# A change to a kernel

A Trainium2 kernel in Tile. Each change is traced through the code before it is run; then its result is given, and at the end why.

## The inputs

From the reference program:

~~~python
D_MODEL = 1024
BATCH = 1
SEQ = 256
DEPTH = 2
GRID_W = 64
CTX_LEN = 256
NORM_EPS = 1e-6
FFN_DIM = 4 * D_MODEL
HEAD_DIM = 64
RWKV_DIM = D_MODEL // 2
RWKV_HEADS = RWKV_DIM // HEAD_DIM
DECAY_LORA = 64
AAA_LORA = 64
GATE_LORA = 128
RWKV_COLS = 3 * RWKV_DIM + DECAY_LORA + AAA_LORA + GATE_LORA
RWKV_GN_EPS = 64e-5
DIFF_V = 2 * HEAD_DIM
DIFF_HEADS = (D_MODEL // 2) // DIFF_V
DIFF_QK = DIFF_HEADS * 2 * HEAD_DIM
DIFF_COLS = 2 * DIFF_QK + DIFF_HEADS * DIFF_V
HYB_IN = RWKV_COLS + DIFF_COLS
MIX_WIDTH = RWKV_DIM + DIFF_HEADS * DIFF_V
Q_BLOCK = 128
ROPE_BASE = 10000.0
ROPE_AXIS = HEAD_DIM // 2
D_INNER = 2 * D_MODEL
SSD_HEAD_DIM = 64
SSD_HEADS = D_INNER // SSD_HEAD_DIM
SSD_GROUPS = 8
SSD_HPG = SSD_HEADS // SSD_GROUPS
D_STATE = 128
CONV_W = 5
CONV_DIM = D_INNER + 2 * SSD_GROUPS * D_STATE
SSD_IN = D_INNER + CONV_DIM + SSD_HEADS
CHUNK = 128
N_EVEN = (DEPTH + 1) // 2
N_ODD = DEPTH // 2
kernel_name = "hybrid_rwkv7_diffattn_ssd_dit"
~~~

The reference program's inputs, by name, type and shape:

~~~text
x: float32 [1, 256, 1024]
c: float32 [1, 1024]
ctx: float32 [1, 256, 1024]
c_ctx: float32 [1024]
ada_w: float32 [2, 1024, 6144]
ada_b: float32 [2, 6144]
norm1_g: float32 [2, 1024]
norm2_g: float32 [2, 1024]
mlp_w1: float32 [2, 1024, 4096]
mlp_w2: float32 [2, 4096, 1024]
hy_w_in: float32 [1, 1024, 3328]
hy_w_out: float32 [1, 1024, 1024]
rwkv_mu: float32 [1, 1792]
rwkv_w0: float32 [1, 2, 512]
rwkv_w_up: float32 [1, 2, 64, 512]
rwkv_a0: float32 [1, 2, 512]
rwkv_a_up: float32 [1, 2, 64, 512]
rwkv_g_up: float32 [1, 128, 512]
rwkv_k_k: float32 [1, 512]
rwkv_k_a: float32 [1, 512]
rwkv_r_k: float32 [1, 8, 64]
rwkv_ln_w: float32 [1, 512]
rwkv_ln_b: float32 [1, 512]
diff_lq1: float32 [1, 64]
diff_lk1: float32 [1, 64]
diff_lq2: float32 [1, 64]
diff_lk2: float32 [1, 64]
diff_subln_g: float32 [1, 128]
ssd_w_in: float32 [1, 1024, 6176]
ssd_conv_w: float32 [1, 5, 4096]
ssd_conv_b: float32 [1, 4096]
ssd_dt_bias: float32 [1, 2, 32]
ssd_a_log: float32 [1, 2, 32]
ssd_d: float32 [1, 32]
ssd_norm_g: float32 [1, 2048]
ssd_w_out: float32 [1, 2048, 1024]
norm_f_g: float32 [1024]
~~~

## The kernel

This version passes the check below. Parts that the changes do not touch are left out, as marked.

~~~python
from contextlib import ExitStack
from itertools import chain, islice
import concourse.bass as bass
import concourse.tile as tile
from concourse import mybir
F32 = mybir.dt.float32
F32R = mybir.dt.float32r
I32 = mybir.dt.int32
AF = mybir.ActivationFunctionType
ALU = mybir.AluOpType
AX = mybir.AxisListType
PSUM = bass.MemoryType.PSUM
DRAM = bass.MemoryType.DRAM
ADD, SUB, MUL, MIN, MAX = ALU.add, ALU.subtract, ALU.mult, ALU.min, ALU.max
D = 1024
T = 256
NT = 512
EPS = 1e-6
GN_EPS = 64e-5
LAM0 = 0.8 - 0.6
NEG_E = -0.6065306597126334
PK = {}
# ... lines 23 to 30 left out
NPK = _o
def _cols(spec):
    d, o = {}, 0
    for n, w in spec:
        d[n] = (o, w)
        o += w
    return d, o
CT, NCT = _cols((("id", 128), ("ones", 128), ("bones", 128), ("mf", 128), ("mb", 128), ("cm", 256)))
CA, NCA = _cols((("perm", 128), ("cos", 256), ("sin", 256)))
CS, NCS = _cols((("trif", 128), ("trib", 128), ("strf", 128), ("strb", 128)))
def build(ctx: ExitStack, tc, xT, cT, pk_d, ct_d, ca_d, cs_d, lora_d, gup_d, cb_d, ada_w, adaT, w_in, w_out, w1, w2,
# ... lines 42 to 44 left out
    def dump(name, ap):
        if dbg is not None and name in dbg:
            nc.sync.dma_start(out=dbg[name], in_=ap)
    const = ctx.enter_context(tc.tile_pool(name="const", bufs=1))
    main = ctx.enter_context(tc.tile_pool(name="main", bufs=1))
    gen = ctx.enter_context(tc.tile_pool(name="gen", bufs=2))
    cm = ExitStack()
    mid = cm.enter_context(tc.tile_pool(name="mid", bufs=1, side="right"))
    dram = ctx.enter_context(tc.tile_pool(name="dram", bufs=1, space=DRAM))
    def ps_pools(stack, *bufs, names=("mm", "g", "ch")):
        for n, b in zip(names, bufs):
            PS[n] = stack.enter_context(tc.tile_pool(name=f"ps_{n}", bufs=b, space=PSUM, reuse_waits="tile"))
    PS = {}
    def mm(o, l, r, start=True, stop=True):
        pe.matmul(o, lhsT=l, rhs=r, start=start, stop=stop)
    def tt(o, a, b, op):
        dve.tensor_tensor(o, a, b, op)
    def ts(o, a, s1, op0, s2=None, op1=None):
        if op1 is None:
            dve.tensor_scalar(o, a, s1, None, op0)
        else:
            dve.tensor_scalar(o, a, s1, s2, op0, op1)
    def stt(o, a, s, b, op0, op1):
        dve.scalar_tensor_tensor(o, a, s, b, op0, op1)
    def actf(o, i, f, scale=1.0, bias=0.0, **kw):
        act.activation(out=o, in_=i, func=f, scale=scale, bias=bias, **kw)
    def psm(shape, name="mm"):
        return PS["mm"].tile(shape, F32, name=name, tag="mm")
    def psg(shape, name="g"):
        return PS["g"].tile(shape, F32, name=name, tag="g")
    def psc(shape, name="ch"):
        return PS["ch"].tile(shape, F32, name=name, tag="ch")
    pk = const.tile([128, NPK], F32, name="pk")
    nc.sync.dma_start(out=pk, in_=pk_d)
    ct = const.tile([128, 256], F32, name="ct")
    nc.sync.dma_start(out=ct, in_=ct_d[:, 0:256])
    def PV(n):
        o, w = PK[n]
        return pk[:, o:o + w]
    ident, ones = ct[:, 0:128], ct[:, 128:256]
    def rsqrt(x, scale, eps, n, tag):
        y, xh, t = (gen.tile([128, n], F32, name="nw_" + k, tag=tag + k) for k in "yxt")
# ... lines 87 to 89 left out
        for _ in range(3):
# ... lines 91 to 100 left out
    def w_raw_tile(shape):
        return wpool.tile(shape, F32, name="wraw", tag="raw", bufs=3)
    def w_raw(view, shape, q=nc.sync):
        r = w_raw_tile(shape)
        q.dma_start(out=r, in_=view)
        return r
    def w_split(raw, shape, eng=dve, cp=False):
        h = wpool.tile(shape, F32R, name="wh", tag="wh", bufs=3)
        l = wpool.tile(shape, F32R, name="wl", tag="wl", bufs=3)
        if cp:
            pool.tensor_copy(h, raw)
        else:
            actf(h, raw, AF.Copy)
        eng.tensor_tensor(l, raw, h.bitcast(F32), SUB)
        return h, l
    def kview(w):
        return w.rearrange("(p j) n -> p j n", j=8)
    def fview(w):
        return w.rearrange("(j p) n -> p j n", p=128)
    def w_tiles(view, c0, n, eng=dve, npool=0, ncp=0):
        for b in range(0, n, 128):
            w = min(128, n - b)
            yield w_split(w_raw(view[:, :, c0 + b:c0 + b + w], [128, 8, w]), [128, 8, w],
                          pool if b < 128 * npool else eng, b < 128 * ncp)
    def gemm(ps, wt, rh, rl, n0, n1, k0=0, start=True, stop=True):
        h, l = wt
        for k in range(8):
            st, sp = start and k == 0, stop and k == 7
            mm(ps, h[:, k], rh[:, k0 + k, n0:n1], st, False)
            mm(ps, h[:, k], rl[:, k0 + k, n0:n1], False, False)
            mm(ps, l[:, k], rh[:, k0 + k, n0:n1], False, sp)
    csil = const.tile([128, 8, 32], F32, name="csil")
    cth = const.tile([128, 16], F32, name="cth")
# ... lines 134 to 137 left out
    mods = [const.tile([128, 6, 2, 8], F32, name=f"mods{l}") for l in range(2)]
    def ada(jobs, alloc, w, ahead=3, q=None):
        tiles = [(l, m, j, c) for l, m in jobs for j in range(8) for c in range(0, D, w)]
        raws = []
        n = w // 8
        def load():
            if tiles:
                l, m, j, c = tiles.pop(0)
                r = alloc([128, w], "araw")
                (nc.sync if q is None else q).dma_start(
                    out=r, in_=ada_w.rearrange("(p j) n -> p j n", j=8)[:, j, m * D + c:m * D + c + w])
                raws.append(r)
        for _ in range(ahead):
            load()
        for l, m in jobs:
            bank = psc([128, 512], "adaps")
            ps, pm = bank[:, 0:256].rearrange("p (a f) -> p a f", a=2), bank[:, 256:272].rearrange("p (j s) -> p j s", s=2)
            for j in range(8):
                for c in range(0, 128, n):
                    r = raws.pop(0).rearrange("p (f j) -> p j f", j=8)
                    for g in range(4):
                        mm(ps[32 * g:32 * g + 32, :, c:c + n], csil[:, j], r[:, g::4], j == 0 and c == 0, j == 7 and c + n == 128)
                    load()
                yield
            row = gen.tile([128, 2, 128], F32, name="adarow", tag="adarow", bufs=1)
            actf(row, ps, AF.Copy)
            for a in range(2):
                mm(pm[:, 4 * a:4 * a + 4], row[:, a], ident.rearrange("p (g e) -> p g e", e=32)[:, :, 0:2])
            o = PK["adab"][0] + l * 48 + m * 8
            bias = pk[:, o:o + 8].unsqueeze(1).to_broadcast([128, 2, 8])
            tt(mods[l][:, m], pm.rearrange("p j s -> p s j"), bias, ADD)
            yield
    def ada_rows(jobs, p, bufs, ahead, q, W):
        cb = p.tile([128, 2, D], F32, name="cb")
# ... lines 172 to 182 left out
        def load():
            if tiles:
                m, j, c = tiles.pop(0)
                raws.append(p.tile([128, W], F32, name="arow", tag="arow", bufs=bufs))
                q.dma_start(out=raws[-1], in_=adaT[m][:, j, c:c + W])
        for _ in range(ahead):
            load()
        yield
        for l, m, ns in jobs:
            sums = gen.tile([128, 2, 8, n], F32, name="asum", tag="asum", bufs=1)
# ... lines 193 to 204 left out
            tt(o, sums[:, 0:ns, :, 0], pk[:, b:b + 8].unsqueeze(1).to_broadcast([128, ns, 8]), ADD)
    def run(*gs):
        while True:
            for g, n in gs:
                for _ in range(n):
                    if next(g, g) is g and g is gs[0][0]:
                        return
    def norm_acc(p, n):
        return [p.tile([128, T], F32, name=f"acc{n}"), None, 0]
    def norm_add(acc, x):
        a, _, n = acc
        acc[2] += 1
        if n == 0:
            actf(a, x, AF.Square)
        else:
            sq = gen.tile([128, T], F32, name="sq", tag="sq" if n < 7 else "nap", bufs=2)
            actf(sq, x, AF.Square)
            if n < 7:
                tt(a, a, sq, ADD)
            else:
                acc[1] = sq
    def norm_rstd(acc):
        ps = psg([128, 2], "nps")
        for i, a in enumerate(acc[0:2]):
            for q in range(2):
                mm(ps[:, q:q + 1], a[:, q * 128:q * 128 + 128], ones[:, 0:1], i == 0 and q == 0, i == 1 and q == 1)
        r = rsqrt(ps, 1.0 / D, EPS, 2, "nr")
        pb = psg([128, T], "npb")
        for q in range(2):
            mm(pb[:, q * 128:q * 128 + 128], r[:, q:q + 1].to_broadcast([128, 128]), ident)
        return pb
    def norm(x, accs, l, gname, m_sh, m_sc, hh, hl, ss, eng=dve):
        g = PV(gname)[:, l * 8:l * 8 + 8]
        pbs, gs = {}, {}
        for s in ss:
            pbs[s] = norm_rstd(accs[s])
            gs[s] = gen.tile([128, 8], F32, name="gs", tag="gs", bufs=2)
            stt(gs[s], mods[l][:, m_sc, s], 1.0, g, ADD, MUL)
        for j in range(8):
            yield
            for s in ss:
                c = slice(s * T, s * T + T)
                t = gen.tile([128, T], F32, name="nap", tag="nap", bufs=2)
                stt(t, x[s][:, j], gs[s][:, j:j + 1], pbs[s], MUL, MUL)
                sh = mods[l][:, m_sh, s, j:j + 1]
                actf(hh[:, j, c], t, AF.Identity, bias=sh)
                eng.scalar_tensor_tensor(hl[:, j, c], t, sh, hh[:, j, c].bitcast(F32), ADD, SUB)
    def halloc():
        hh = main.tile([128, 8, NT], F32R, name="hh", tag="hh")
        hl = main.tile([128, 8, NT], F32R, name="hl", tag="hl")
        return hh, hl
    def residual(ps, x, l, m, j, accs=None, dst=None, ss=None):
        dst = dst or x
        for i, s in enumerate(ss or range(len(x))):
            stt(dst[s][:, j], ps[:, i * T:i * T + T], mods[l][:, m, s, j:j + 1], x[s][:, j], MUL, ADD)
            if accs is not None:
                norm_add(accs[s], dst[s][:, j])
    E2 = [slice(0, 64), slice(64, 128)]
    Q = lambda d, b: slice(64 * d + 32 * b, 64 * d + 32 * b + 32)
    with ExitStack() as c1:
# ... lines 265 to 267 left out
        reg = c1.enter_context(tc.tile_pool(name="reg", bufs=1))
        cr = reg.tile([128, NCT - 256], F32, name="cr")
        def CV(n):
            o, w = CT[n]
            return cr[:, o - 256:o - 256 + w]
        def r4(shape, name):
            return reg.tile(shape, F32, name=name, tag="r4", bufs=6)
        wv = kview(w_in)
        todo, ready = [], []
        def w_unit():
            w_ahead(3)
            return ready.pop(0)
        def w_ahead(n):
            while todo and len(ready) < n:
                v, c, k, eng = todo.pop(0)
                r, h, l = (reg.tile([128, 4, 128], dt, name=nm, tag=nm, bufs=b)
                           for nm, dt, b in (("rw", F32, 3), ("rh", F32R, 3), ("rl", F32R, 3)))
                nc.sync.dma_start(out=r, in_=v[:, k:k + 4, c:c + 128])
                actf(h, r, AF.Copy)
                eng.tensor_tensor(l, r, h.bitcast(F32), SUB)
                ready.append((h, l))
        def unit(ps, ah, al, k0, start, stop, c=slice(0, NT), wt=None):
            h, l = wt or w_unit()
            for k in range(4):
                mm(ps, h[:, k], ah[:, k0 + k, c], start and k == 0, False)
                mm(ps, h[:, k], al[:, k0 + k, c], False, False)
                mm(ps, l[:, k], ah[:, k0 + k, c], False, stop and k == 3)
        def in_half(ps, i):
            unit(ps, hh, hl, 4 * i, i == 0, i == 1)
        def enqueue(v, cols, ks=(0, 4), engs=(pool,)):
            todo.extend((v, c, k, engs[i % len(engs)]) for i, c in enumerate(cols) for k in ks)
        for k in (0, 4):
            enqueue(wv, [1536, 512], (k,), (dve,))
        enqueue(wv, [0, 1024], (0, 4), (dve,))
        for hp in range(1, 4):
            enqueue(wv, [512 + 128 * hp, 128 * hp, 1024 + 128 * hp], (0, 4), (dve,))
        enqueue(wv, [1664], (0, 4), (dve,))
        for hd in range(4):
            enqueue(wv, [1792 + 512 * i + 128 * hd for i in range(3)])
        def split(src, hi, lo):
            actf(hi, src, AF.Copy)
            tt(lo, src, hi.bitcast(F32), SUB)
        with tc.tile_pool(name="x0", bufs=1) as xp:
            x0 = [xp.tile([128, 8, T], F32, name=f"x0{s}") for s in range(2)]
            nc.sync.dma_start(out=x0[0], in_=xT)
            nc.sync.dma_start(out=x0[1], in_=cT)
            i = iter(range(16))
            araw = lambda sh, n: r4(sh, n) if next(i) % 3 else xp.tile(sh, F32, name=n, tag="araw", bufs=3)
            run((ada([(0, 0), (0, 1)], araw, D), 1))
            w_ahead(3)
            hh, hl = halloc()
            gs = {}
            for s in range(2):
                acc = norm_acc(xp, s)
                for j in range(8):
                    norm_add(acc, x0[s][:, j])
                pb = norm_rstd(acc)
                for j in range(8):
                    tt(x0[s][:, j], x0[s][:, j], pb, MUL)
                gs[s] = gen.tile([128, 8], F32, name="gs", tag="gs", bufs=2)
                stt(gs[s], mods[0][:, 1, s], 1.0, PV("n1")[:, 0:8], ADD, MUL)
            for j in range(8):
                for s in range(2):
                    c = slice(s * T, s * T + T)
                    t = gen.tile([128, T], F32, name="nap", tag="nap", bufs=2)
                    m_ = gs[s][:, j:j + 1], mods[0][:, 0, s, j:j + 1]
                    actf(hh[:, j, c], x0[s][:, j], AF.Identity, scale=m_[0], bias=m_[1])
                    ts(t, x0[s][:, j], m_[0], MUL, m_[1], ADD)
                    tt(hl[:, j, c], t, hh[:, j, c].bitcast(F32), SUB)
        dump("mods0", mods[0][:, 0:2])
        dump("hh", hh.bitcast(F32))
        dump("hl", hl.bitcast(F32))
        mixd = dram.tile([128, 8, NT], F32, name="mixd")
        bond = [dram.tile([128, 4, T], F32, name=f"bond{i}") for i in range(2)]
        gated = dram.tile([128, 4, NT], F32, name="gated")
        vtd = dram.tile([NT, 512], F32, name="vtd")
        ard = dram.tile([128, 2, 4, 512], F32, name="ard")
        bkd = dram.tile([128, 4, 1024], F32, name="bkd")
        scr = [[dram.tile([128, 1024], F32, name=f"{n}scr{i}") for n in "LZY"] for i in range(2)]
        def ar_tile(p, name):
            return p.tile([128, 2, 4, 4, 2, 64], F32, name="AR", tag=name)
        def bk_tile(p, name):
            return p.tile([128, 4, 4, 4, 64], F32, name="BK", tag=name)
        R1, R0 = dict(AR=ar_tile(mid, "ar"), BK=bk_tile(mid, "bk")), {}
        for i, R in enumerate((R0, R1)):
            R["PC"] = reg.tile([128, 2, 4, 4], F32, name=f"PC{i}")
            R["TT"] = reg.tile([128, 4, 8, 64], F32, name=f"TT{i}")
        def rwkv_T(R, s, eng):
            L_, Z_, Y_ = scr[s]
            TT = R["TT"]
# ... lines 358 to 365 left out
            Z = r4([128, 32, 32], "Z")
# ... lines 367 to 370 left out
            for q in range(31):
                n, m = 31 - q, q + 1
                tb = reg.tile([128, 256], F32, name="tb", tag="tb", bufs=1)
# ... lines 374 to 382 left out
            ZX = r4([128, 4, 8, 32], "ZX")
# ... lines 384 to 414 left out
        ca = reg.tile([128, NCA], F32, name="ca")
        nc.sync.dma_start(out=ca, in_=ca_d)
        with tc.tile_pool(name="prep", bufs=1) as pp:
            def ring(name, shape, bufs):
                return pp.tile(shape, F32, name=name, tag=name, bufs=bufs)
            lora = pp.tile([128, 1024], F32, name="lora")
            nc.sync.dma_start(out=lora, in_=lora_d)
            gup = pp.tile([128, 512], F32, name="gup")
            nc.sync.dma_start(out=gup, in_=gup_d)
            sm = pp.tile([128, 60], F32, name="sm")
            w0h, a0h, kkh, kah, ka1, rkh = sm[:, 0:8], sm[:, 8:16], sm[:, 16:20], sm[:, 20:24], sm[:, 24:28], sm[:, 28:32]
            mu1, muh = sm[:, 32:46], sm[:, 46:60]
            ts(mu1, PV("mu"), -1.0, MUL, 1.0, ADD)
            ts(muh, PV("mu"), 0.5, MUL)
            ts(w0h, PV("w0"), 0.5, MUL)
            ts(a0h, PV("a0"), 0.5, MUL)
            ts(kkh, PV("kk"), 0.5, MUL)
            ts(kah, PV("ka"), 0.5, MUL)
            ts(ka1, PV("ka"), -0.5, MUL, 1.0, ADD)
            ts(rkh, PV("rk"), 0.5, MUL)
            wda = pp.tile([128, NT], F32, name="wda")
            sg = pp.tile([128, NT], F32, name="sg")
            e1s = [pp.tile([128, 2, 4, 66], F32, name=f"e1{i}") for i in range(2)]
# ... lines 438 to 441 left out
            rot = [0]
            def bank():
                rot[0] += 1
                return PS["x"].tile([128, NT], F32, name="inps", tag="x") if rot[0] % 3 == 0 else psm([128, NT], "inps")
            def shiftmix(n, o, ps=None):
                if ps is None:
                    ps = bank()
                    in_half(ps, 0)
                    yield
                    in_half(ps, 1)
                p3 = lambda a: a.rearrange("p (s t) -> p s t", s=2)
                actf(o, ps, AF.Identity, scale=mu1[:, n:n + 1])
                for i, j in ((slice(0, T - 1), slice(1, T)), (slice(1, T), slice(0, T - 1))):
                    stt(p3(o)[:, :, j], p3(ps)[:, :, i], muh[:, n:n + 1], p3(o)[:, :, j], MUL, ADD)
            def kk_norm(hp, k):
                sq = ring("smq", [128, NT], 2)
                actf(sq, k, AF.Square, scale=PV("kk")[:, hp:hp + 1])
                nps = psg([128, 4, 2], "kkps")
                for q in range(4):
                    mm(nps[:, q], sq[:, q * 128:q * 128 + 128], CV("bones")[:, 0:128:64])
                yield
                rn = rsqrt(nps.rearrange("p q e -> p (q e)"), 1.0, 1e-12, 8, "kn")
                kb = psg([128, NT], "kkb")
                for q in range(4):
                    for e in range(2):
                        mm(kb[E2[e], q * 128:q * 128 + 128], rn[:, 2 * q + e:2 * q + e + 1].to_broadcast([128, 64]),
                           ident)
                kk2 = ring("kk2", [128, NT], 2)
                stt(kk2, k, kkh[:, hp:hp + 1], kb, MUL, MUL)
                kks.append(kk2)
                yield
            def v_tok(hp, v):
                vp = psg([128, 4, 128], "vp")
                for q in range(4):
                    pe.transpose(vp[:, q], v[:, q * 128:q * 128 + 128], ident)
                vt = ring("vtk", [128, 4, 128], 2)
                actf(vt, vp, AF.Copy)
                nc.scalar.dma_start(
                    out=vtd.rearrange("(q p) c -> p q c", p=128)[:, :, hp * 128:hp * 128 + 128], in_=vt)
            def stream(hp, s, krv):
                R = (R0, R1)[s]
# ... lines 483 to 487 left out
                if s == 1:
                    AR, BK = R["AR"][:, :, hp], R["BK"][:, hp]
                else:
                    AR, BK = r4([128, 2, 4, 2, 64], "ARs"), r4([128, 4, 4, 64], "BKs")
# ... lines 492 to 540 left out
                bsum = gen.tile([128, T], F32, name="bsum", tag="sq", bufs=2)
                pool.tensor_tensor(bsum, km_[:, 0], km_[:, 1], ADD)
                stt(bsum, bsum, rkh[:, hp:hp + 1], r_, MUL, MUL)
                bp = psg([128, T], "bp")
                mm(bp, CV("bones"), bsum)
                bo = reg.tile([128, T], F32, name="bo", tag="bo", bufs=2)
                tt(bo, v_, bp, MUL)
                nc.sync.dma_start(out=bond[s][:, hp], in_=bo)
            def gate(hp):
                gp = psg([128, NT], "gt")
                mm(gp, gup[:, hp * 128:hp * 128 + 128], sg)
                gs_ = ring("smq", [128, NT], 2)
                actf(gs_, gp, AF.Copy)
                nc.scalar.dma_start(out=gated[:, hp], in_=gs_)
            def units():
                p2 = [bank() for _ in range(2)]
                for i in range(2):
                    for ps in p2:
                        in_half(ps, i)
                    yield
                yield from shiftmix(12, wda, p2.pop(0))
                actf(wda[0:64], wda[0:64], AF.Tanh)
                yield
                for hp in range(4):
                    krvs.append([])
                    for sec in (1, 0, 2):
                        krvs[hp].append(ring("krv", [128, NT], 6))
                        yield from shiftmix(4 * sec + hp, krvs[hp][-1], p2.pop() if p2 else None)
                        yield
                yield from shiftmix(13, sg)
                actf(sg, sg, AF.Tanh, scale=0.5)
                ts(sg, sg, 0.5, MUL, 0.5, ADD)
                yield
                for _ in range(2):
                    early.append(psm([128, NT], "inps"))
                    for i in range(2):
                        in_half(early[-1], i)
                        yield
            krvs, kks, early = [], [], []
            T1, T0 = rwkv_T(R1, 1, dve), rwkv_T(R0, 0, dve)
            after = {}
            step = lambda g, n=1: lambda: [next(g, None) for _ in range(n)]
            for hp in range(4):
                K = (lambda hp: (yield from kk_norm(hp, krvs[hp][0])))(hp)
                S1, S0 = ((lambda hp, s: (yield from stream(hp, s, krvs[hp])))(hp, s) for s in (1, 0))
                for u, f in ((2, step(S1)), (3, step(K)), (4, step(K)), (5, step(S0)), (6, step(S1)),
                             (7, lambda hp=hp: v_tok(hp, krvs[hp][2])), (8, step(S1)), (8, step(S0)), (10, step(S0))):
                    after.setdefault(2 + 6 * hp + u, []).append(f)
            for hp in range(4):
                after.setdefault(28 + hp, []).append(lambda hp=hp: gate(hp))
            after[26].append(step(T1))
            after[27].append(step(T1, 31))
            after[31].append(step(T0))
            A = ada([(0, m) for m in range(2, 5)], lambda sh, n: ring("arow", sh, 4), 512, 3, (None, nc.scalar)[0])
            with ExitStack():
# ... lines 596 to 605 left out
        at = c1.enter_context(tc.tile_pool(name="at", bufs=1, reuse_waits="tile"))
        S = at.tile([128, 2, 4, 2, 64], F32, name="S")
        pool.memset(S.rearrange("p d h e v -> p (d h e v)"), 0.0)
        def rwkv_pre(R, s, st, G):
            chs = (st, 3 - st)
            G["tok"] = r4([128, 2, 4, 128], "tok")
            UV = G["UV"] = at.tile([128, 2, 8, 64], F32, name="UV", tag="UV", bufs=2)
# ... lines 613 to 631 left out
        def rwkv_step(R, st, G, s):
            chs = (st, 3 - st)
            UV = G["UV"]
# ... lines 635 to 647 left out
            r_ = at.tile([128, 8, 64], F32, name="r_", tag="r_")
# ... lines 649 to 685 left out
        def rwkv_chain():
            G = {}
            yield from rwkv_pre(R1, 1, 0, G)
            for i in range(8):
                R, st, s = (R1, i, 1) if i < 4 else (R0, i - 4, 0)
                if st == 0:
                    R["Y"] = at.tile([128, 2, 8, 64], F32, name="Y", tag=f"Y{s}")
# ... lines 693 to 696 left out
                P = rwkv_pre(R1 if j < 4 else R0, int(j < 4), j % 4, Gn) if j < 8 else iter(())
# ... lines 698 to 701 left out
                G = Gn
        def load_r0():
            R0["AR"], R0["BK"] = ar_tile(main, "hh"), bk_tile(main, "hl")
            for d in range(2):
                nc.sync.dma_start(out=R0["AR"][:, d].rearrange("p h c i t -> p (h c i t)"),
                                  in_=ard[:, d].rearrange("p h n -> p (h n)"))
                nc.sync.dma_start(out=R0["BK"][:, 2 * d:2 * d + 2].rearrange("p h c i t -> p (h c i t)"),
                                  in_=bkd[:, 2 * d:2 * d + 2].rearrange("p h n -> p (h n)"))
        def rwkv_ln(R, i):
            Y = R["Y"][:, i]
            sm8 = lambda n: gen.tile([128, 8], F32, name=n, tag=n)
# ... lines 713 to 717 left out
            sq = at.tile([128, 8, 64], F32, name="lnsq", tag="r_")
# ... lines 719 to 724 left out
        def rwkv_out(R, s):
            cs_ = slice(s * T, s * T + T)
            for hp in range(4):
# ... lines 728 to 732 left out
                t1 = reg.tile([128, T], F32, name="ot", tag="ot", bufs=2)
                bo = gen.tile([128, T], F32, name="bo", tag="nap", bufs=2)
                ga_ = gen.tile([128, T], F32, name="ga_", tag="sq", bufs=2)
# ... lines 736 to 746 left out
        pa = ca_.enter_context(tc.tile_pool(name="pa", bufs=1, reuse_waits="tile"))
        def ring(name, shape, bufs):
            return pa.tile(shape, F32, name=name, tag=name, bufs=bufs)
        AV = lambda n: ca[:, CA[n][0]:CA[n][0] + CA[n][1]]
        lam = pa.tile([128, 4], F32, name="lam")
        sub8 = pa.tile([128, 1], F32, name="sub8")
        ts(sub8, PV("sub"), 1.0 - LAM0, MUL)
        pv = PV("lam")
        lp = pa.tile([128, 2, 64], F32, name="lamp")
# ... lines 756 to 761 left out
        H = {}
        def proj(hd):
            qT, kT, qr, vt = H[hd] = [ring(n, sh, 2) for n, sh in (
                ("qT", [128, NT]), ("kT", [128, NT]), ("qr", [128, T]), ("vt", [128, 4, 128]))]
            def rope(dst, o):
                rp = psg([128, T], "rope")
                mm(rp, AV("perm"), dst[:, 0:T])
                t = gen.tile([128, T], F32, name="rt", tag="nap", bufs=2)
                tt(t, rp, AV("sin"), MUL)
                tt(o, dst[:, 0:T], AV("cos"), MUL)
                tt(o, o, t, ADD)
# ... lines 773 to 790 left out
        def att_a(hd, s, qi):
            qT, kT, qr, vt = H[hd][:4]
            k0 = NT - (NT if s == 0 else T)
            P = []
# ... lines 795 to 800 left out
            for m in range(2):
                sc = scs[m]
                st_ = gen.tile([128, 4], F32, name="st_", tag=f"st{m}")
# ... lines 804 to 815 left out
        def att_b(hd, s, qi, p0):
            wp = psg([128, 4, 128], "awt")
            ks = slice(0 if s == 0 else 2, 4)
            for k in range(4)[ks]:
                pe.transpose(wp[:, k], p0[:, k * 128:k * 128 + 128], ident)
            wt_ = ring("awt", [128, 4, 128], 2)
            actf(wt_[:, ks], wp[:, ks], AF.Copy)
            return wt_
        def att_c(hd, s, qi, wt_):
            vt = H[hd][3]
            if (s, qi) == (1, 0):
                H[hd] += [ring("O", [128, 2, 2, 128], 2), gen.tile([128, 4], F32, name="ssq", tag="ssq")]
            O, ssq = H[hd][4:]
            op = psg([128, 128], "aop")
            k0 = 0 if s == 0 else 2
            for k in range(k0, 4):
                mm(op, wt_[:, k], vt[:, k], k == k0, k == 3)
            actf(O[:, s, qi], op, AF.Copy)
            junk = reg.tile([128, 128], F32, name="junk", tag="junk")
            actf(junk, O[:, s, qi], AF.Square, accum_out=ssq[:, 2 * s + qi:2 * s + qi + 1])
        def att_d(hd):
            O, ssq = H[hd][4:]
            r = rsqrt(ssq, 1.0 / 128, EPS, 4, "an")
            for s in range(2):
                for qi in range(2):
                    i = 2 * s + qi
                    ts(O[:, s, qi], O[:, s, qi], r[:, i:i + 1], MUL)
        def att_e(hd):
            O = H[hd][4]
            op = psg([128, NT], "aot")
            for i in range(4):
                pe.transpose(op[:, i * 128:i * 128 + 128], O[:, i // 2, i % 2], ident)
            t1 = ring("at1", [128, NT], 1)
            ts(t1, op, sub8, MUL)
            nc.sync.dma_start(out=mixd[:, 4 + hd], in_=t1)
        def attention():
# ... lines 852 to 854 left out
            P = iter(())
            for i in range(len(us) + 3):
                if i < len(us) and i % 4 == 0:
                    for c in P:
                        yield c
                    P = proj(i // 4 + 1) if i < 12 else iter(())
# ... lines 861 to 873 left out
        def merge(main_, fill, share):
            b = 0.0
            for _ in main_:
                b += share
                while b > 0:
                    c = next(fill, None)
                    if c is None:
                        break
                    b -= c
        def mix_in(ks):
            for k in ks:
                c = slice(T if k < 4 else 0, NT)
                ma = aw.tile([128, NT], F32, name="ma", tag="ma", bufs=2)
                nc.sync.dma_start(out=ma[:, c], in_=mixd[:, k, c])
                split(ma[:, c], mh[:, k, c], ml[:, k, c])
                yield 0
        kept = {}
        def out_proj(k0, js, ss=(0, 1)):
            n = T * len(ss)
            for j in js:
                ps = psm([128, n], "wo")
                wt = kept.pop(j, None) or w_unit()
                if ss == (1,) and j > 4:
                    kept[j] = wt
                unit(ps, mh, ml, k0, True, True, slice(ss[0] * T, ss[0] * T + n), wt)
                residual(ps, X, 0, 2, j, nrm if k0 == 0 else None, None, ss)
                if ss == (0,):
                    w_ahead(len(ready) + 1)
                yield 2.6 * len(ss) / 2
        F = attention()
        C = rwkv_chain()
# ... lines 905 to 920 left out
        mh = mid.tile([128, 8, NT], F32R, name="mh", tag="ar")
        ml = mid.tile([128, 8, NT], F32R, name="ml", tag="bk")
        xm = cm.enter_context(tc.tile_pool(name="xm", bufs=1, side="right", reuse_waits="tile"))
        X = [xm.tile([128, 8, T], F32, name=f"x{s}") for s in range(2)]
# ... lines 925 to 927 left out
        aw = c1.enter_context(tc.tile_pool(name="aw", bufs=1, reuse_waits="tile"))
        wov = fview(w_out)
        def w_out_tiles():
            for j in range(0, 8, 2):
                enqueue(wov, (128 * j, 128 * j + 128), (4,))
                enqueue(wov, (128 * j, 128 * j + 128), (0,))
            yield from mix_in(range(4, 8))
            yield from out_proj(4, (0, 1))
            yield from mix_in(range(4))
            yield from out_proj(0, (0, 1), (1,))
            for j in range(2, 8, 2):
                yield from out_proj(4, (j, j + 1))
                yield from out_proj(0, (j, j + 1), (1,))
        W = w_out_tiles()
# ... lines 942 to 964 left out
    wpool = ctx.enter_context(tc.tile_pool(name="w", bufs=2, reuse_waits="tile"))
    def gemm_first(pss, wts, rh, rl, n, lat_norm=None):
        m = n % NT or T
        def prods(ps, wt, k, c, start, stop):
            if len(wt) == 1:
                if k % 2:
                    for i, b in enumerate((rh, rl)):
                        for j in (k - 1, k):
                            mm(ps[32 * (j % 4):32 * (j % 4) + 32, c], wt[0][:, j], b[:, j, c].bitcast(F32),
                               start and i == 0, stop and i == 1)
                return
            for i, (a, b) in enumerate(((0, rh), (0, rl), (1, rh))):
                mm(ps[:, c], wt[a][:, k], b[:, k, c], start and i == 0, stop and i == 2)
# ... lines 978 to 986 left out
    def mlp(l, x, pool_, hh, hl, accs, lat_norm=None, rstd=None, dst=None, fill=None, next_norm=None):
# ... lines 988 to 991 left out
        def m1(c, n=0):
            if c > 3:
                return
            if c not in hid:
                p, th, tl = (pool_, f"hid_h{c % 2}", f"hid_l{c % 2}") if c % 2 or l else (mid, "ar", "bk")
                hid[c] = [p.tile([128, 8, nt], F32R, name="hid", tag=t) for t in (th, tl)]
# ... lines 998 to 1004 left out
            for ps, (i, _) in zip(pss, its):
                r = pool_.tile([128, nt], F32, name="relu", tag="relu", bufs=3)
                if rstd is None:
                    actf(r, ps, AF.Relu)
                else:
                    sh = gen.tile([128, 1], F32, name="sh", tag="sh", bufs=3)
# ... lines 1011 to 1013 left out
                h, q = hid[c][0][:, i], pool_.tile([128, nt], F32, name="sqr", tag="sqr", bufs=2)
# ... lines 1015 to 1054 left out
    late = ctx.enter_context(tc.tile_pool(name="late", bufs=1, reuse_waits="tile"))
    xl = late.tile([128, 8, T], F32, name="xl")
    cx = ExitStack()
    xcp = cx.enter_context(tc.tile_pool(name="xcp", bufs=1, reuse_waits="tile"))
    xc = xcp.tile([128, 8, T], F32, name="xc")
    nrm = [norm_acc(xcp, s) for s in range(2)]
    with tc.tile_pool(name="mlp0", bufs=1, reuse_waits="tile") as mp:
        AD = ada_rows([(0, 5, 2), (1, 0, 2), (1, 1, 2)] + [(1, m, 1) for m in range(2, 6)], mp, 2, 2, (nc.sync, nc.gpsimd, nc.scalar)[0], 512)
        h2 = []
        def next_norm(s):
            if s:
                h2[:] = halloc()
            yield from norm([xl, xc], nrm, 1, "n1", 0, 1, *h2, (s,), (dve, pool)[0 >> s & 1])
# ... lines 1068 to 1070 left out
    X = [xl, xc]
    dump("x2", xl)
    hh, hl = h2
    ORDER = "abeababeab"
    sv = kview(s_in)
    ov = [fview(s_out[i * 1024:i * 1024 + 1024]) for i in range(2)]
    E = lambda i: (dve, pool)[i]
# ... lines 1078 to 1084 left out
    def w_next():
        while specs and len(split_) < 1 + 1:
            split_.extend(w_tiles(*specs.pop(0)))
        return split_.pop(0)
# ... lines 1089 to 1092 left out
    with ExitStack() as c1:
        sp = c1.enter_context(tc.tile_pool(name="ssd", bufs=1, reuse_waits="tile"))
        cst = sp.tile([128, NCS], F32, name="cst")
        nc.sync.dma_start(out=cst, in_=cs_d)
        SV = lambda n: cst[:, CS[n][0]:CS[n][0] + CS[n][1]]
        yg = sp.tile([128, 16, T], F32, name="yg")
        dts = sp.tile([128, 4, 64], F32, name="dts")
        om = sp.tile([128, 2, 64], F32, name="om")
        cst_tok = sp.tile([128, 2, 64], F32, name="cst_tok")
        csd = dram.tile([64, T], F32, name="csd")
        cwh = sp.tile([128, 160], F32, name="cwh")
        cbh = sp.tile([128, 32], F32, name="cbh")
        ts(cwh, PV("cw"), 0.5, MUL)
        ts(cbh, PV("cb"), 0.5, MUL)
        def t1k(shape, name, **kw):
            return sp.tile(shape, F32, name=name, tag="t1k", bufs=4)
        def t2k(shape, name, **kw):
            return sp.tile(shape, F32, name=name, tag="t2k", bufs=4)
        ps = done.pop(0)
        sel = sp.tile([128, 32], F32, name="sel")
# ... lines 1113 to 1122 left out
        actf(e, e, AF.Exp, scale=-1.0)
# ... lines 1124 to 1134 left out
        av = sp.tile([128, 64], F32, name="av")
# ... lines 1136 to 1154 left out
        omL, eT = (sp.tile([128, 64], F32, name=n) for n in ("omL", "eT"))
# ... lines 1156 to 1168 left out
        def conv(ps, t, o, ns):
            p3 = lambda a: a.rearrange("p (s t) -> p s t", s=ns)
            a = t2k([128, ns * T], "cva")
            w = lambda k: cwh[:, 5 * t + k:5 * t + k + 1]
            actf(a, ps, AF.Identity, scale=w(2), bias=cbh[:, t:t + 1])
            for d in (-2, -1, 1, 2):
                i, j = slice(max(d, 0), T + min(d, 0)), slice(max(-d, 0), T - max(d, 0))
                stt(p3(a)[:, :, j], p3(ps)[:, :, i], w(d + 2), p3(a)[:, :, j], MUL, ADD)
            th = t2k([128, ns * T], "cvt")
            actf(th, a, AF.Tanh)
            stt(o, th, 1.0, a, ADD, MUL)
        def stage_a(g):
            BT = sp.tile([128, NT], F32, name="BT", tag="BT", bufs=2)
            CT_ = sp.tile([128, T], F32, name="CT_", tag="CT_", bufs=2)
            xs = sp.tile([128, 2, NT], F32, name="xs", tag="xs", bufs=2)
            sz = sp.tile([128, 2, T], F32, name="sz", tag="sz", bufs=2)
# ... lines 1185 to 1211 left out
        def decays(g):
            cs = sp.tile([128, 2, 4, T], F32, name="csb", tag="csb", bufs=1)
            nc.sync.dma_start(
                out=cs, in_=csd.rearrange("(d h) t -> d h t", d=2)[:, 4 * g:4 * g + 4].partition_broadcast(128))
            eL = sp.tile([128, 2, 2, T], F32, name="eL", tag="eL", bufs=2)
# ... lines 1217 to 1220 left out
            Rs = [sp.tile([128, 2, 4, 128], F32, name="R", tag="R", bufs=4) for _ in range(2)]
# ... lines 1222 to 1233 left out
        def stage_b(g):
# ... lines 1235 to 1242 left out
            CB = sp.tile([128, 2, 2, 128], F32, name="CB", tag="CB", bufs=1)
            for d in range(2):
                tt(CB[:, d], cb, SV(("trif", "trib")[d]).unsqueeze(1).to_broadcast([128, 2, 128]), MUL)
            xd = sp.tile([128, 2, 2, 256], F32, name="xd", tag="xd", bufs=1)
            xo = sp.tile([128, 2, 2, 256], F32, name="xo", tag="xo", bufs=1)
            xw = sp.tile([128, 2, 256], F32, name="xw", tag="xw", bufs=1)
# ... lines 1249 to 1269 left out
            H = sp.tile([128, 2, 2, 256], F32, name="H", tag="H", bufs=2)
# ... lines 1271 to 1281 left out
            for i in range(2):
# ... lines 1283 to 1303 left out
                yield
        def group_norm(gs):
            n = 2 * len(gs)
            np_ = psg([128, n], "gn")
# ... lines 1308 to 1324 left out
        for g in range(8):
            A, B = stage_a(g + 1) if g < 7 else iter(()), stage_b(g)
            E_ = decays(g + 1) if g < 7 else iter(())
# ... lines 1328 to 1333 left out
            if g == 6:
                yh = main.tile([128, 16, T], F32R, name="yh", tag="hh")
                yl = main.tile([128, 16, T], F32R, name="yl", tag="hl")
# ... lines 1337 to 1343 left out
    X = [xl]
    accs = [norm_acc(late, i) for i in range(2)]
    with tc.tile_pool(name="mlp1", bufs=1, reuse_waits="tile") as mp:
        hh, hl = (mp.tile([128, 8, T + 2], F32R, name=n, tag=n) for n in ("uh", "ul"))
        rstd = mp.tile([128, T], F32, name="rstd")
        gs = mp.tile([128, 8], F32, name="gs1")
# ... lines 1350 to 1363 left out
    ot = main.tile([128, 8, T], F32, name="ot", tag="hl")
# ... lines 1365 to 1368 left out
    pb = norm_rstd(accs[1])
    pbs = main.tile([128, T], F32, name="pbs", tag="hh")
# ... lines 1371 to 1378 left out
def _np_consts():
# ... lines 1380 to 1382 left out
    def put(n, a):
        for spec, c in tabs:
            if n in spec:
                o, w = spec[n]
                c[:a.shape[0], o:o + w] = a
    p = np.arange(128)[:, None]
    put("id", np.eye(128, dtype=f))
    put("id64", np.tile(np.eye(64, dtype=f), (2, 1)))
# ... lines 1391 to 1418 left out
    put("cm", np.tile((np.arange(256) % 64 != 0).astype(f)[None], (128, 1)))
# ... lines 1420 to 1425 left out
def _layout(inp):
# ... lines 1427 to 1430 left out
    def put(n, a):
        o, w = PK[n]
        pk[:, o:o + w] = a
    pj = lambda v: v.reshape(-1, 128, 8).transpose(1, 0, 2).reshape(128, -1)
    jp = lambda v: v.reshape(-1, 128).T
    rep = lambda v: np.tile(v.reshape(1, -1), (128, 1))
# ... lines 1437 to 1457 left out
    def cols(w):
        r, n = w.shape
        return np.ascontiguousarray(w.reshape(r, 128, 8).transpose(0, 2, 1)).reshape(r, n)
# ... lines 1461 to 1464 left out
    arrs = dict(
        xT=tr(g["x"][0]), cT=tr(g["ctx"][0]), pk=pk, ct=ct, ca=ca, cs=cs, lora=lora, gup=g["rwkv_g_up"][0],
        cb=np.tile(np.concatenate([g["c"].reshape(-1), g["c_ctx"].reshape(-1)]), (128, 1)),
# ... lines 1468 to 1471 left out
def kernel(**inputs):
# ... lines 1473 to 1477 left out
    for name, a in _layout(inputs).items():
        arrays[f"in_{name}_dram"] = a
        args.append(nc.dram_tensor(f"in_{name}_dram", a.shape, mybir.dt.from_np(a.dtype), kind="ExternalInput").ap())
    args.append(nc.dram_tensor("out_0_dram", (128, 8, T), F32, kind="ExternalOutput").ap())
# ... lines 1482 to 1488 left out
~~~

## The check

Each version is built for the chip and then run in the instruction-level simulator with its race detector on. The run must end, and the outputs must be finite and agree with the reference within bounds. A version can fail by a data race, a semaphore race, a deadlock, NaN or inf, wrong values, a read of memory that it has not written, or a refusal by the build. The simulator fills memory that was never written with NaN and refuses most reads of bytes that still belong to an earlier tile. Tile gives a tile its slot at its first write; tiles of one tag take their slots in the order in which the code first writes them, while other ready work may be reordered; a deadlock over slots is found when the kernel is built.

## Change 1, to the kernel above

~~~diff
--- before.py
+++ after.py
@@ -273,15 +273,15 @@
         def r4(shape, name):
             return reg.tile(shape, F32, name=name, tag="r4", bufs=6)
         wv = kview(w_in)
-        todo, ready = [], []
+        todo, ready, raws_ = [], [], []
         def w_unit():
             w_ahead(3)
             return ready.pop(0)
         def w_ahead(n):
             while todo and len(ready) < n:
                 v, c, k, eng = todo.pop(0)
-                r, h, l = (reg.tile([128, 4, 128], dt, name=nm, tag=nm, bufs=b)
-                           for nm, dt, b in (("rw", F32, 3), ("rh", F32R, 3), ("rl", F32R, 3)))
+                r, h, l = (raws_.pop(0) if raws_ and nm == "rw" else reg.tile([128, 4, 128], dt, name=nm, tag=nm, bufs=3)
+                           for nm, dt in (("rw", F32), ("rh", F32R), ("rl", F32R)))
                 nc.sync.dma_start(out=r, in_=v[:, k:k + 4, c:c + 128])
                 actf(h, r, AF.Copy)
                 eng.tensor_tensor(l, r, h.bitcast(F32), SUB)
@@ -297,8 +297,8 @@
         def enqueue(v, cols, ks=(0, 4), engs=(pool,)):
             todo.extend((v, c, k, engs[i % len(engs)]) for i, c in enumerate(cols) for k in ks)
         for k in (0, 4):
-            enqueue(wv, [1536, 512], (k,), (dve,))
-        enqueue(wv, [0, 1024], (0, 4), (dve,))
+            enqueue(wv, [1536, 512, 0], (k,), (dve,))
+        enqueue(wv, [1024], (0, 4), (dve,))
         for hp in range(1, 4):
             enqueue(wv, [512 + 128 * hp, 128 * hp, 1024 + 128 * hp], (0, 4), (dve,))
         enqueue(wv, [1664], (0, 4), (dve,))
@@ -307,32 +307,61 @@
         def split(src, hi, lo):
             actf(hi, src, AF.Copy)
             tt(lo, src, hi.bitcast(F32), SUB)
+        rot = [0]
+        def bank():
+            rot[0] += 1
+            return PS["x"].tile([128, NT], F32, name="inps", tag="x") if rot[0] % 3 == 0 else psm([128, NT], "inps")
+        x0 = mid.tile([128, 2, 8, T], F32, name="x0", tag="ar")
+        pv_ = mid.tile([128, 2, 4, NT], F32R, name="pv_", tag="bk")
+        bsb = reg.tile([128, 3, 2], F32, name="bsb")
         with tc.tile_pool(name="x0", bufs=1) as xp:
-            x0 = [xp.tile([128, 8, T], F32, name=f"x0{s}") for s in range(2)]
-            nc.sync.dma_start(out=x0[0], in_=xT)
-            nc.sync.dma_start(out=x0[1], in_=cT)
+            for s, v in enumerate((xT, cT)):
+                nc.sync.dma_start(out=x0[:, s], in_=v)
+            er = xp.tile([128, 6, 4, 128], F32, name="er")
+            raws_.extend(er[:, i] for i in range(6))
             i = iter(range(16))
             araw = lambda sh, n: r4(sh, n) if next(i) % 3 else xp.tile(sh, F32, name=n, tag="araw", bufs=3)
-            run((ada([(0, 0), (0, 1)], araw, D), 1))
+            A = ada([(0, 1), (0, 0)], araw, D)
+            run((islice(A, 5), 1))
             w_ahead(3)
+            run((islice(A, 4), 1))
             hh, hl = halloc()
-            gs = {}
+            gs = []
             for s in range(2):
                 acc = norm_acc(xp, s)
                 for j in range(8):
-                    norm_add(acc, x0[s][:, j])
+                    norm_add(acc, x0[:, s, j])
                 pb = norm_rstd(acc)
                 for j in range(8):
-                    tt(x0[s][:, j], x0[s][:, j], pb, MUL)
-                gs[s] = gen.tile([128, 8], F32, name="gs", tag="gs", bufs=2)
+                    tt(x0[:, s, j], x0[:, s, j], pb, MUL)
+                gs.append(gen.tile([128, 8], F32, name="gs", tag="gs", bufs=2))
                 stt(gs[s], mods[0][:, 1, s], 1.0, PV("n1")[:, 0:8], ADD, MUL)
             for j in range(8):
                 for s in range(2):
                     c = slice(s * T, s * T + T)
+                    g = gs[s][:, j:j + 1]
+                    ph, pl = (pv_[:, 0, j - 4, c], pv_[:, 1, j - 4, c]) if j > 3 else (hh[:, j, c], hl[:, j, c])
+                    actf(ph, x0[:, s, j], AF.Copy, scale=g)
+                    stt(pl, x0[:, s, j], g, ph.bitcast(F32), MUL, SUB)
+            p3 = [bank() for _ in range(3)]
+            for ps in p3:
+                unit(ps, hh, hl, 0, True, False)
+                run((islice(A, 3), 1))
+            run((A, 1))
+            bps = psg([128, 3, 2], "bps")
+            for t in range(3):
+                for k in range(8):
+                    mm(bps[:, t], er[:, 3 * (k // 4) + t, k % 4], mods[0][:, 0, :, k], k == 0, k == 7)
+            actf(bsb, bps, AF.Copy)
+            for ps in p3:
+                unit(ps, pv_[:, 0], pv_[:, 1], 0, False, True)
+            for j in (0, 1, 2, 3, 4, 5, 6, 7):
+                for s in range(2):
+                    c = slice(s * T, s * T + T)
                     t = gen.tile([128, T], F32, name="nap", tag="nap", bufs=2)
                     m_ = gs[s][:, j:j + 1], mods[0][:, 0, s, j:j + 1]
-                    actf(hh[:, j, c], x0[s][:, j], AF.Identity, scale=m_[0], bias=m_[1])
-                    ts(t, x0[s][:, j], m_[0], MUL, m_[1], ADD)
+                    actf(hh[:, j, c], x0[:, s, j], AF.Identity, scale=m_[0], bias=m_[1])
+                    ts(t, x0[:, s, j], m_[0], MUL, m_[1], ADD)
                     tt(hl[:, j, c], t, hh[:, j, c].bitcast(F32), SUB)
         dump("mods0", mods[0][:, 0:2])
         dump("hh", hh.bitcast(F32))
@@ -439,20 +468,21 @@
                 e = e.rearrange("p d c t -> p (d c) t")
                 pool.memset(e[:, :, 0:1], 1.0)
                 pool.memset(e[:, :, 65:66], 1.0)
-            rot = [0]
-            def bank():
-                rot[0] += 1
-                return PS["x"].tile([128, NT], F32, name="inps", tag="x") if rot[0] % 3 == 0 else psm([128, NT], "inps")
-            def shiftmix(n, o, ps=None):
-                if ps is None:
+            def shiftmix(n, o):
+                if p3:
+                    i, ps = 3 - len(p3), p3.pop(0)
+                    for s in range(2):
+                        c = slice(s * T, s * T + T)
+                        actf(ps[:, c], ps[:, c], AF.Identity, bias=bsb[:, i, s:s + 1])
+                else:
                     ps = bank()
                     in_half(ps, 0)
                     yield
                     in_half(ps, 1)
-                p3 = lambda a: a.rearrange("p (s t) -> p s t", s=2)
+                v3 = lambda a: a.rearrange("p (s t) -> p s t", s=2)
                 actf(o, ps, AF.Identity, scale=mu1[:, n:n + 1])
                 for i, j in ((slice(0, T - 1), slice(1, T)), (slice(1, T), slice(0, T - 1))):
-                    stt(p3(o)[:, :, j], p3(ps)[:, :, i], muh[:, n:n + 1], p3(o)[:, :, j], MUL, ADD)
+                    stt(v3(o)[:, :, j], v3(ps)[:, :, i], muh[:, n:n + 1], v3(o)[:, :, j], MUL, ADD)
             def kk_norm(hp, k):
                 sq = ring("smq", [128, NT], 2)
                 actf(sq, k, AF.Square, scale=PV("kk")[:, hp:hp + 1])
@@ -553,19 +583,18 @@
                 actf(gs_, gp, AF.Copy)
                 nc.scalar.dma_start(out=gated[:, hp], in_=gs_)
             def units():
-                p2 = [bank() for _ in range(2)]
-                for i in range(2):
-                    for ps in p2:
-                        in_half(ps, i)
-                    yield
-                yield from shiftmix(12, wda, p2.pop(0))
+                yield
+                yield
+                yield from shiftmix(12, wda)
                 actf(wda[0:64], wda[0:64], AF.Tanh)
                 yield
                 for hp in range(4):
                     krvs.append([])
                     for sec in (1, 0, 2):
                         krvs[hp].append(ring("krv", [128, NT], 6))
-                        yield from shiftmix(4 * sec + hp, krvs[hp][-1], p2.pop() if p2 else None)
+                        if hp == 0 and sec == 0:
+                            yield
+                        yield from shiftmix(4 * sec + hp, krvs[hp][-1])
                         yield
                 yield from shiftmix(13, sg)
                 actf(sg, sg, AF.Tanh, scale=0.5)
~~~

### Trace

**1. The diff, hunk by hunk.**
- Weight ring: a list `raws_` supplies the `rw` destination while it is non-empty. `rh` and `rl` keep three slots each.
- Enqueue: order becomes columns 1536, 512, 0 at k=0, then the same three at k=4, then 1024.
- Main hunk: `bank`/`rot` move up. `x0` goes to mid tag "ar", `pv_` to mid tag "bk", and `bsb` is new in reg. `er` [128,6,4,128] is new in the x0 pool. `ada` runs in pieces, three banks `p3` open early, and `bps` computes a shift term in a "g" bank.
- `shiftmix`: pops `p3` and adds `bsb` in place in PSUM. The lambda is renamed `v3`.
- `units`: `p2` is removed and yields are adjusted.

**2. Space.** `x0` is 2·8·256·4 = 16384 B, equal to the AR tile under "ar" (2·4·4·2·64·4 = 16384 B). `pv_` is 2·4·512·4 = 16384 B, equal to BK under "bk". `er` is 6·4·128·4 = 12288 B, replacing 16384 B of old x0 tiles in that pool. `bsb` is 24 B. No growth of note.

**3. Does the job order of `ada` still give the modulations in time?** Each job yields 8 times in the `j` loop and once after `tt(mods[l][:, m], ...)`, so two jobs make 18 yields. `islice(A, 5)` and `islice(A, 4)` reach 9, so job (0,1) is complete before `stt(gs[s], mods[0][:, 1, s], ...)`. Three slices of 3 in the `p3` loop reach 18, so `mods[0][:, 0]` is written before `bps` reads it. `run` stops at exhaustion of the slice without pulling an extra item from A. This place is sound.

**4. Algebra of the split.** The first products use g·x alone: `actf(ph, ..., AF.Copy, scale=g)` and `stt(pl, ..., g, ph, MUL, SUB)`. The missing shift contributes W^T·shift, a constant per output row and stream. `bps[:, t]` is that sum over k = 0..7, and `actf(ps[:, c], ..., bias=bsb[:, i, s:s + 1])` adds it. `i, ps = 3 - len(p3), p3.pop(0)` evaluates left to right and gives i = 0, 1, 2 for sections 1536, 512, 0, the order in which shiftmix(12), shiftmix(4) and shiftmix(0) run. The algebra agrees.

**5. Which slice of `er` does each load fill?** `raws_.extend(er[:, i] for i in range(6))`, popped from the front. `todo` begins (1536,0), (512,0), (0,0), (1536,4), (512,4), (0,4), so er0..er5 hold them in that order. The index `3 * (k // 4) + t` picks the right one: t=2, k=4 gives er5, column 0 with k=4. The mapping is right once all six loads exist.

**6. Are all six loads issued before `bps`?** The only loader is `w_ahead`, with `while todo and len(ready) < n`.
- `w_ahead(3)` after `islice(A, 5)`: ready goes 0 to 3; writes er0, er1, er2.
- First trip of `for ps in p3: unit(...)`: `w_unit` calls `w_ahead(3)` with 3 ready, so nothing loads; the pop leaves 2.
- Second trip: one load, er3; the pop leaves 2.
- Third trip: one load, er4; the pop leaves 2 (er3, er4).
- `run((A, 1))` and `ada`'s own `load()` fill only `araw` tiles and never call `w_ahead`.

So five slices are written. Next comes `mm(bps[:, t], er[:, 3 * (k // 4) + t, k % 4], ...)`. For t=0 the slices are er0 and er3; for t=1, er1 and er4; for t=2, er2 and then, from k=4, er5.

**7. Can anything write er5 first?** The sixth `todo` entry is taken only by the next `w_unit`, in `for ps in p3: unit(ps, pv_[:, 0], pv_[:, 1], 0, False, True)`, which stands after the `bps` loop and `actf(bsb, bps, AF.Copy)`. Dependencies follow program order, so that DMA is a write after the matmul's read and is made to wait for it. Reordering of ready work cannot bring it in front. `er` as a tile has its slot from the er0 write, but the 2048 bytes per partition of er5 have had no writer under that tile. The read therefore meets NaN fill, or bytes left by some earlier tile. Whether an earlier tile used that address depends on lines left out; both cases are the same class of fault.

**8. Could the first `w_ahead` count be greater than 3, from leftovers?** `ready` starts empty at `todo, ready, raws_ = [], [], []`, and every statement from there to `bps` is printed apart from `norm_rstd`'s inner `rsqrt`, which takes no weight list. The count of five stands.

**9. Remaining places.** `bank()` gives psm, psm, then PS["x"]. The opening of pool x is in lines left out, so its existence at this point is not settled here. The `p3` groups stay open in separate tiles while `ada` and `bps` use "ch" and "g" banks. The Trainium skill's PSUM page says a `first_mm` clears written bits over its whole bank in the written quadrants, so a separate bank leaves the open sums alone. Inside `bps` the groups t=0, 1, 2 run one after another in disjoint columns, so a later clear does not hurt a finished one. Overwriting hh for j = 0..3 after the first units read it is a tracked write-after-read. The added operands are legal: ScalarE writes fp32 to PSUM in place, and `bias` is a [128,1] SBUF column.

**10. Weighing.** One fault is found, and it is met on every schedule: the t=2, k=4 matmul of `bps` reads `er[:, 5, 0]` one load too early. It comes before any output comparison, and before the NaN could travel through `bsb[:, 2]` into the r projection of head pair 0. The forecast is a read of unwritten memory, with NaN as the less likely label for the same event.

Verdict before the run: it reads memory that it has not written, or goes out of bounds (chance of passing: 4 in 100).

### Result

The version read memory that it had not written, or went out of bounds.

~~~text
RuntimeError: Attempt to read data for sbuf tensor er_105 (id: 16) accessed memory that's uninitialized
~~~

## Trying a fix

Steps 6 and 7 found this fault. `er_105` (id: 16) is the tile `er`; the message names no slice, and the unwritten one is `er[:, 5]`, read at t=2, k=4. The sixth load must stand before the `bps` loop; `w_ahead(3)` supplies it.

~~~diff
--- before.py
+++ after.py
@@ -349,4 +349,5 @@
                 run((islice(A, 3), 1))
             run((A, 1))
+            w_ahead(3)
             bps = psg([128, 3, 2], "bps")
             for t in range(3):
~~~

Two units are ready there, so `w_ahead(3)` issues exactly one load, column 0 at k=4, into the last slice of `raws_`. Its `rh` and `rl` tiles reuse slots whose matmuls stand earlier, so no slot wait can close a circle and no space is added. The later pops keep their order. What remains is a hidden second fault: wrong values in the split shift, or trouble over the early banks, which rest partly on left-out pool lines. Chance of passing: 88 in 100.

The patched version passed the check.

The run confirms the count of loads and that the early banks and the split shift agree in the simulator; the patched version was not run on a chip. The patch cures the fault: `er[:, 5]` has its DMA before the read. It keeps the whole change, and gives up only that the sixth unit's load, cast and subtraction could be issued after the `bps` loop. No other printed place reads a raw slice by index.

## Why change 1 failed

Bytes of a tile that a matmul reads must have a writer earlier in program order; the code and the message give this rule. Before the change each `rw` tile was read only inside `w_ahead`, by `actf(h, r, AF.Copy)` and the subtraction just after its DMA, so no read could run ahead of its load. A chip would be harmed too: the matmuls would take whatever SBUF held, and `bsb[:, 2]` would put a wrong shift into the r projection of head pair 0. That outcome was not run.

The trace in hindsight. The forecast was right. Step 6 decided it, with the count of loads 3, 0, 1, 1, and step 7 closed the escape that the sixth slice might be written first. Recounted, the 18 yields of `ada` in step 3, the 12288 bytes for `er` in step 2, the 2048 bytes per slice in step 7 and five slices written against six read all hold. Step 9 left open where pool x is entered, which rests on left-out lines; the patched version, which uses the same `bank()` calls, settles that for the build and simulator. Step 7 left open NaN fill or an earlier tile's bytes; the message says uninitialized. The run showed no second fault.

To carry over. When a lazily filled weight ring is also read directly by slice index, count the loads issued by each call that can load, up to that read, including calls that load nothing because the ready list is full, and compare the total with the number of slices that the read needs.
